# Residual block with pooling and gated convolution mixing, then a squared-ReLU MLP

A Trainium2 kernel in raw Bass, and a series of changes to it. Each change is traced through the code, then its result is given.

The kernel keeps the residual stream in SBUF as eight tiles of 128 rows and runs a mixing stage, a squared-ReLU MLP in chunks, and a final norm. PE transposes tiles and multiplies. ACT and DVE split each operand of `products` into a high and a low part, and `products` uses three matmuls. Up groups use PSUM banks 0 and 1, down groups banks 2 to 5, and tile transposes banks 6 and 7, with 0 and 1 added in norm 0. SP streams weights through four `raw` slots, and GpSimd applies the mixing gain to those of `w_in`. Explicit semaphores order the engines: counts such as `xt_ready`, `w_ready`, `up_done` and `bank_read` say which group of a fixed sequence is finished.

## The inputs

The reference program's inputs, by name, type and shape:

~~~text
x: float32 [1, 1024, 1024]
norm_mix_g: float32 [1, 1024]
w_in: float32 [1, 1024, 2048]
conv_w: float32 [1, 3, 512]
pool_w: float32 [1, 4, 128, 128]
pool_scale: float32 [1, 512]
w_out: float32 [1, 1024, 1024]
norm_mlp_g: float32 [1, 1024]
w_ff1: float32 [1, 1024, 4096]
w_ff2: float32 [1, 4096, 1024]
norm_final_g: float32 [1024]
~~~

## The kernel

This version passes the check below. Parts that the changes do not touch are left out, as marked.

~~~python
from contextlib import ExitStack
import concourse.bass as bass
from concourse import mybir
P = 128
T = 1024
D = 1024
HALF = 512
TILES = T // P
DB = D // P
KC = 4
D_FF = 4 * D
CHUNKS = D_FF // (KC * P)
CONV = 512
WINDOWS = (2, 4, 8, 16)
TAPS = 3
EPS = 1e-6
PAD = 16
STAGES = 4
UP_SLOTS = 2
MIX_UNITS = [("v", 0), ("v", 1), ("v", 2), ("v", 3), ("h", 0), ("pw", 0), ("c", 0), ("b", 0),
             ("h", 1), ("c", 1), ("b", 1), ("h", 2), ("c", 2), ("b", 2), ("h", 3), ("c", 3), ("b", 3)]
MIX_COLUMN = {"h": 0, "b": CONV, "c": 2 * CONV, "v": 3 * CONV}
MIX_LOADS = [("v", 0), ("v", 1), ("v", 2), ("out", 4), ("v", 3), ("out", 5), ("h", 0), ("out", 6),
# ... lines 24 to 26 left out
CHUNK_LOADS = [("ff1", 0), ("ff1", 1), ("ff2", 0), ("ff1", 2), ("ff2", 1), ("ff1", 3), ("ff2", 2), ("ff2", 3)]
N_MIX_LOADS = len(MIX_LOADS)
N_CHUNK_LOADS = len(CHUNK_LOADS)
assert N_CHUNK_LOADS % STAGES == 0
UP_BANKS, DOWN_BANKS = 2, 4
G_PAIR = 0
G_PW = 4
G_POOL = G_PW + 8
G_CONV = G_POOL + 16
G_MLP = G_CONV + 16
UP_ORDER = [u for u in MIX_UNITS if u not in (("v", 0), ("v", 1), ("pw", 0))]
S_MLP = 2 * len(UP_ORDER)
ORDER_FIRST = [(0, 0), (1, 0), (0, 1), (1, 1), (2, 0), (2, 1), (3, 0), (3, 1)]
ORDER_LATER = [(j, h) for j in range(KC) for h in range(2)]
LAST_OF_UNIT = {order_id: {j: max(i for i, (u, _) in enumerate(order) if u == j) for j in range(KC)}
                for order_id, order in (("first", ORDER_FIRST), ("later", ORDER_LATER))}
A_MLP = 16
N_CONV_BLOCKS = CONV // P
ROW_TAPS, ROW_SCALE, ROW_GAIN, N_ROWS = 0, 12, 16, 24
ROWS_BANK = 5
WARM_BANK = 4
WARM = (2, 0, 0, 0, 4)
def up_group(unit, half):
    return 2 * UP_ORDER.index(unit) + half
def load_number(c, pos):
    return N_MIX_LOADS + N_CHUNK_LOADS * c + pos
def build(nc, x, norm_mix_g, w_in, conv_w, pool_w, pool_scale, w_out, norm_mlp_g, w_ff1, w_ff2,
          norm_final_g, out):
    F32, F32R = mybir.dt.float32, mybir.dt.float32r
    ACT, ALU = mybir.ActivationFunctionType, mybir.AluOpType
# ... lines 57 to 60 left out
    with ExitStack() as ctx:
        def sb(name, shape, dt=F32):
            return ctx.enter_context(nc.sbuf_tensor(name, shape, dt))
        def sem(name):
            return ctx.enter_context(nc.semaphore(name))
# ... lines 66 to 71 left out
        down_lo = sb("down_lo", [P, KC, D], F32R)
        up_hi = sb("up_hi", [P, UP_SLOTS, D], F32R)
        up_lo = sb("up_lo", [P, UP_SLOTS, D], F32R)
        raw = sb("raw", [P, STAGES, D])
        scratch = sb("scratch", [P, 3, PAD + T])
        ident = sb("ident", [P, P])
        counts = sb("counts", [P, WINDOWS[-1]])
        head = sb("head", [P, WINDOWS[-1]])
        rows = sb("rows", [N_ROWS, P])
        cols = sb("cols", [P, N_ROWS])
        ones = sb("ones", [P, P])
        warm = sb("warm", [P, HALF])
        rstd_row = sb("rstd_row", [P, T])
        sumsq = sb("sumsq", [P, 2, 3 * TILES])
        half_mean = sb("half_mean", [P, 3 * TILES])
        meansq = sb("meansq", [P, 3 * TILES])
        root = sb("root", [P, 3 * TILES])
        guess = sb("guess", [P, 3 * TILES])
        newton = sb("newton", [P, 2, 3 * TILES])
        rstd = sb("rstd", [P, 3 * TILES])
        psum = [ctx.enter_context(nc.psum_tensor(f"bank{b}", [P, HALF], F32)) for b in range(8)]
        row = [scratch[:, i, PAD:PAD + T] for i in range(3)]
        gain = row[2]
        diagonal = row[2].rearrange("p (m t) -> p m t", t=P)
        x_landed = [sem(f"x_landed{m}") for m in range(TILES)]
        raw_landed = [sem(f"raw_landed{s}") for s in range(STAGES)]
        gain_landed, rows_landed, stored = sem("gain_landed"), sem("rows_landed"), sem("stored")
        ident_zeroed, ident_ready, consts_ready = sem("ident_zeroed"), sem("ident_ready"), sem("consts_ready")
        cols_transposed, cols_ready = sem("cols_transposed"), sem("cols_ready")
        ones_ready, w_gained = sem("ones_ready"), sem("w_gained")
        diagonal_ready, rstd_spread, rstd_row_ready = sem("diagonal_ready"), sem("rstd_spread"), sem("rstd_row_ready")
        squared, mean_ready, root_ready = sem("squared"), sem("mean_ready"), sem("root_ready")
        table_loaded = sem("table_loaded")
        squared_late = sem("squared_late")
        half_mean_ready, h_ready = sem("half_mean_ready"), sem("h_ready")
        newton_step, rstd_ready, normed = sem("newton_step"), sem("rstd_ready"), sem("normed")
        transposed, xt_hi_ready, xt_ready = sem("transposed"), sem("xt_hi_ready"), sem("xt_ready")
        w_hi_ready, w_ready = sem("w_hi_ready"), sem("w_ready")
        up_done, down_done = sem("up_done"), sem("down_done")
        bank_read = [sem(f"bank_read{b}") for b in range(UP_BANKS + DOWN_BANKS)]
        window_added, head_ready, pooled = sem("window_added"), sem("head_ready"), sem("pooled")
        u_hi_ready, u_ready = sem("u_hi_ready"), sem("u_ready")
        tap_done, y_ready = sem("tap_done"), sem("y_ready")
        squared_relu = sem("squared_relu")
        act_hi_ready, act_ready = sem("act_hi_ready"), sem("act_ready")
        def up_bank(s):
            return s % UP_BANKS
        def down_bank(g):
            return UP_BANKS + g % DOWN_BANKS
        def transpose_bank(norm, m, q):
            return (6, 7, 0, 1)[(2 * m + q) % 4] if norm == 0 else 6 + q
        def wait_group(eng, kind, base, step, c=0):
            eng.wait_ge(up_done if kind == "up" else down_done, base + 1 + step * c)
        def wait_bank_read(eng, kind, base, step, c=0):
            if kind == "up":
                i = base // UP_BANKS
                unit = UP_ORDER[i] if base < S_MLP else None
                gates = sum(u[0] == "b" for u in UP_ORDER[:i])
                if unit and unit[0] == "b":
                    eng.wait_ge(y_ready, 2 * unit[1] + base % 2 + 1)
                else:
                    eng.wait_ge(bank_read[up_bank(base)], i - gates + 1 + step // UP_BANKS * c)
            elif G_PW <= base < G_POOL:
                eng.wait_ge(act_ready, base - G_PW + 1)
            else:
                maps = 2 if base >= G_POOL else 0
                eng.wait_ge(bank_read[down_bank(base)], base // DOWN_BANKS - maps + 1 + step // DOWN_BANKS * c)
        def wait_unit(eng, unit):
            if unit == ("pw", 0):
                wait_group(eng, "down", G_PW + 7, 0)
            elif unit in UP_ORDER:
                wait_group(eng, "up", up_group(unit, 1), 0)
            else:
                wait_group(eng, "down", G_PAIR + 2 + unit[1], 0)
        def split_target(what, c, u=None):
            kind, j = what
            if kind in ("out", "ff2"):
                return down_hi[:, j % KC, :], down_lo[:, j % KC, :], D
            if kind == "ff1":
                slot = (len(MIX_UNITS) + j) % UP_SLOTS
            else:
                slot = MIX_UNITS.index(what) % UP_SLOTS
            width = KC * P if kind == "pw" else D
            return up_hi[:, slot, 0:width], up_lo[:, slot, 0:width], width
        block = ctx.enter_context(nc.Block())
        @block.sync
        def _(sp):
            def load(n0, per_chunk, what, c):
                kind, j = what
                slot = n0 % STAGES
                if n0 >= STAGES:
                    sp.wait_ge(w_ready, n0 - STAGES + 1 + per_chunk * c)
                dst = raw[:, slot, :]
                if kind == "out":
                    src = w_out[0, j * P:(j + 1) * P, :]
                elif kind == "ff2":
                    src = w_ff2[0, bass.ds(c * (KC * P) + j * P, P), :]
                elif kind == "ff1":
                    dst = dst.rearrange("p (k e) -> p k e", e=P)
                    src = w_ff1_cols[:, :, bass.ds(c * (KC * P) + j * P, P)]
                elif kind == "pw":
                    dst = dst[:, 0:KC * P].rearrange("p (g e) -> p g e", e=P)
                    src = pool_w[0].rearrange("g c e -> c g e")
                else:
                    e0 = MIX_COLUMN[kind] + j * P
                    dst = dst.rearrange("p (k e) -> p k e", e=P)
                    src = w_in_cols[:, :, e0:e0 + P]
                sp.dma_start(dst, src).then_inc(raw_landed[slot], 16)
            def load_gain(g):
                sp.dma_start(gain, g.partition_broadcast(P)).then_inc(gain_landed, 16)
            def load_tile(m):
                sp.dma_start(stream[:, m, :], x_tiles[m]).then_inc(x_landed[m], 16)
            load_tile(0)
            load(0, 0, MIX_LOADS[0], 0)
            for m in range(1, 5):
                load_tile(m)
            load(1, 0, MIX_LOADS[1], 0)
            for m in range(5, TILES):
                load_tile(m)
            for n in range(2, N_MIX_LOADS):
                load(n, 0, MIX_LOADS[n], 0)
                if MIX_LOADS[n] == ("c", 1):
                    sp.wait_ge(u_ready, KC)
                    load_gain(norm_mlp_g[0])
            for pos in range(N_CHUNK_LOADS):
                load(load_number(0, pos), 0, CHUNK_LOADS[pos], 0)
            sp.wait_ge(normed, TILES)
            load_gain(norm_final_g)
            with sp.Fori(1, CHUNKS) as c:
                for pos in range(N_CHUNK_LOADS):
                    load(load_number(0, pos), N_CHUNK_LOADS, CHUNK_LOADS[pos], c)
            for m in range(TILES - 1):
                sp.wait_ge(normed, TILES + 2 * m + 2)
                sp.dma_start(out_tiles[m], stream[:, m, :]).then_inc(stored, 16)
            for half in range(2):
                part = slice(half * HALF, (half + 1) * HALF)
                sp.wait_ge(normed, TILES + 2 * (TILES - 1) + half + 1)
                sp.dma_start(out_tiles[TILES - 1, :, part], stream[:, TILES - 1, part]).then_inc(stored, 16)
            sp.wait_ge(stored, 16 * (TILES + 1))
        @block.gpsimd
        def _(pool):
            nc.gpsimd.memset(ones[:, :], 1.0).then_inc(ones_ready, 1)
            nc.gpsimd.memset(warm[:, :], 0.0).then_inc(ones_ready, 1)
            nc.gpsimd.memset(ident[:, :], 0.0).then_inc(ident_zeroed, 1)
            pool.wait_ge(ident_zeroed, 1)
            nc.gpsimd.affine_select(out=ident[:, :], in_=ident[:, :], compare_op=ALU.not_equal, fill=1.0,
                                    base=0, pattern=[[-1, P]], channel_multiplier=1).then_inc(ident_ready, 1)
            nc.gpsimd.memset(scratch[:, :, 0:PAD], 0.0).then_inc(consts_ready, 1)
            for t in range(WINDOWS[-1]):
                nc.gpsimd.memset(counts[:, t:t + 1], 1.0 / (t + 1)).then_inc(consts_ready, 1)
            pool.wait_ge(cols_ready, 1)
            for n, (kind, _) in enumerate(MIX_LOADS):
                if kind in MIX_COLUMN:
                    pool.wait_ge(raw_landed[n % STAGES], 16 * (n // STAGES + 1))
                    block_k = raw[:, n % STAGES, :].rearrange("p (k e) -> p k e", e=P)
                    nc.gpsimd.tensor_tensor(block_k, block_k,
                                            cols[:, ROW_GAIN:ROW_GAIN + DB].unsqueeze(2).to_broadcast([P, DB, P]),
                                            ALU.mult).then_inc(w_gained, 1)
        N_CONSTS = 1 + WINDOWS[-1]
        @block.scalar
        def _(act):
            def split_hi(what, n0, per_chunk=0, c=0):
                hi, _, width = split_target(what, c)
                if what[0] in MIX_COLUMN:
                    act.wait_ge(w_gained, sum(kind in MIX_COLUMN for kind, _ in MIX_LOADS[:n0]) + 1)
                else:
                    act.wait_ge(raw_landed[n0 % STAGES], 16 * (n0 // STAGES + 1) + 16 * (per_chunk // STAGES) * c)
                nc.scalar.activation(hi, raw[:, n0 % STAGES, 0:width], ACT.Copy).then_inc(w_hi_ready, 1)
            def split_mix_hi(what):
                n = MIX_LOADS.index(what)
                if what[0] != "out":
                    u = MIX_UNITS.index(what)
                    if u >= UP_SLOTS:
                        wait_unit(act, MIX_UNITS[u - UP_SLOTS])
                elif what[1] < KC:
                    wait_group(act, "down", G_CONV - 1, 0)
                split_hi(what, n)
            def root_of_mean(q, at):
                act.wait_ge(mean_ready, q + 1)
                nc.scalar.activation(root[:, at], meansq[:, at], ACT.Sqrt).then_inc(root_ready, 1)
            def root_mean_square(norm, m):
                i = norm * TILES + m
                base = G_CONV if norm == 1 else G_MLP + 16 * (CHUNKS - 1)
                for half in range(2):
                    part = slice(half * HALF, (half + 1) * HALF)
                    wait_bank_read(act, "down", base + 2 * m + half, 0)
                    if norm == 1 and m >= 2:
                        act.wait_ge(transposed, 2 * TILES + 2 * (m - 1))
                    nc.scalar.activation(row[m % 2][:, part], stream[:, m, part], ACT.Square,
                                         accum_out=sumsq[:, half, i:i + 1]).then_inc(squared, 1)
                root_of_mean(i - TILES + 1, slice(i, i + 1))
            def transpose_hi(norm, m):
                for q in range(2):
                    n = 2 * (norm * TILES + m) + q
                    act.wait_ge(transposed, n + 1)
                    nc.scalar.activation(xt_hi[:, 4 * q:4 * q + 4, m * P:(m + 1) * P],
                                         psum[transpose_bank(norm, m, q)][:, :].rearrange(
                                             "p (k t) -> p k t", t=P),
                                         ACT.Copy).then_inc(xt_hi_ready, 1)
            def sum_of_squares(m):
                act.wait_ge(x_landed[m], 16)
                if m >= 2:
                    act.wait_ge(squared, m - 1)
                nc.scalar.activation(row[m % 2], stream[:, m, :], ACT.Square,
                                     accum_out=sumsq[:, 0, m:m + 1]).then_inc(squared, 1)
            act.wait_ge(ones_ready, 1)
            nc.scalar.activation(root[:, 0:1], ones[:, 0:1], ACT.Sqrt).then_inc(table_loaded, 1)
            act.dma_start(rows[ROW_GAIN:ROW_GAIN + DB, :],
                          norm_mix_g[0].rearrange("(k p) -> k p", p=P)).then_inc(rows_landed, 16)
            act.dma_start(rows[ROW_TAPS:ROW_TAPS + 12, :],
                          conv_w[0].rearrange("t (j p) -> (t j) p", p=P)).then_inc(rows_landed, 16)
            act.dma_start(rows[ROW_SCALE:ROW_SCALE + 4, :],
                          pool_scale[0].rearrange("(j p) -> j p", p=P)).then_inc(rows_landed, 16)
            transpose_hi(0, 0)
            act.wait_ge(cols_transposed, 1)
            nc.scalar.activation(cols[:, :], psum[ROWS_BANK][:, 0:N_ROWS], ACT.Copy).then_inc(cols_ready, 1)
            transpose_hi(0, 1)
            split_mix_hi(("v", 0))
            transpose_hi(0, 2)
            transpose_hi(0, 3)
            for m in range(4):
                sum_of_squares(m)
            transpose_hi(0, 4)
            split_mix_hi(("v", 1))
            act.wait_ge(table_loaded, 1)
            root_of_mean(0, slice(0, TILES))
            for m in range(5, TILES):
                transpose_hi(0, m)
            for half in range(2):
                act.wait_ge(rstd_spread, half + 1)
                nc.scalar.activation(rstd_row[:, half * HALF:(half + 1) * HALF], psum[6 + half][:, :],
                                     ACT.Copy).then_inc(rstd_row_ready, 1)
            split_mix_hi(("v", 2))
            for j in range(KC):
                if j >= 1:
# ... lines 307 to 342 left out
                    transpose_hi(1, m - 2)
            def relu(order, c, i):
                k, half = order[i]
                act.wait_ge(squared_relu, i - 1 + 8 * c) if not (isinstance(c, int) and c == 0 and i < 2) else None
                wait_group(act, "up", S_MLP + i, 8, c)
                r = row[0][:, (i % 2) * HALF:(i % 2 + 1) * HALF]
                nc.scalar.activation(r, psum[up_bank(i)][:, :], ACT.Relu).then_inc(bank_read[up_bank(i)], 1)
                wait_bank_read(act, "up", S_MLP + i, 8, c)
                nc.scalar.activation(act_hi[:, k, half * HALF:(half + 1) * HALF], r,
                                     ACT.Square).then_inc(act_hi_ready, 1)
            def split_ff1(j, c, order_id):
                wait_group(act, "up", S_MLP + LAST_OF_UNIT[order_id][j - 2], 8, c)
                pos = CHUNK_LOADS.index(("ff1", j))
                split_hi(("ff1", j), load_number(0, pos), N_CHUNK_LOADS, c)
            def split_ff2(k, c):
                pos = CHUNK_LOADS.index(("ff2", k))
                split_hi(("ff2", k), load_number(0, pos), N_CHUNK_LOADS, c)
            def split_next_ff1(c):
                for j in range(2):
                    wait_group(act, "up", S_MLP + LAST_OF_UNIT["later"][2 + j], 8, c)
                    split_hi(("ff1", j), load_number(1, j), N_CHUNK_LOADS, c)
            transpose_hi(1, TILES - 2)
# ... lines 365 to 400 left out
        def _(dve):
            def split_lo(what, n0, per_chunk=0, c=0):
                hi, lo, width = split_target(what, c)
                dve.wait_ge(w_hi_ready, n0 + 1 + per_chunk * c)
                nc.vector.tensor_tensor(lo, raw[:, n0 % STAGES, 0:width], hi.bitcast(F32),
                                        ALU.subtract).then_inc(w_ready, 1)
            def split_mix_lo(what):
                split_lo(what, MIX_LOADS.index(what))
            def reciprocal_root(q, at):
                dve.wait_ge(root_ready, q + 1)
                nc.vector.reciprocal(guess[:, at], root[:, at]).then_inc(newton_step, 1)
                dve.wait_ge(newton_step, 4 * q + 1)
                nc.vector.tensor_tensor(newton[:, 0, at], guess[:, at], guess[:, at],
# ... lines 414 to 422 left out
                                        ALU.mult).then_inc(rstd_ready, 1)
                dve.wait_ge(rstd_ready, q + 1)
            def normalise(norm, m):
                i = norm * TILES + m
                q = i - TILES + 1
                at = slice(i, i + 1)
                dve.wait_ge(squared, TILES // 2 + 2 * (q - 1) + 1)
                nc.vector.tensor_scalar(half_mean[:, at], sumsq[:, 0, at], 1.0 / D, EPS, ALU.mult,
                                        ALU.add).then_inc(half_mean_ready, 1)
                dve.wait_ge(half_mean_ready, q)
                dve.wait_ge(squared, TILES // 2 + 2 * (q - 1) + 2)
                nc.vector.scalar_tensor_tensor(meansq[:, at], sumsq[:, 1, at], 1.0 / D, half_mean[:, at],
                                               ALU.mult, ALU.add).then_inc(mean_ready, 1)
                reciprocal_root(q, at)
                if m == 0:
                    dve.wait_ge(gain_landed, 16 * norm)
                if norm == 1:
                    nc.vector.scalar_tensor_tensor(row[m % 2], stream[:, m, :], rstd[:, at], gain,
                                                   ALU.mult, ALU.mult).then_inc(normed, 1)
                else:
                    for half in range(2):
                        part = slice(half * HALF, (half + 1) * HALF)
                        nc.vector.scalar_tensor_tensor(stream[:, m, part], stream[:, m, part], rstd[:, at],
                                                       gain[:, part], ALU.mult, ALU.mult).then_inc(normed, 1)
            def transpose_lo(norm, m):
                for q in range(2):
                    n = 2 * (norm * TILES + m) + q
                    hi = xt_hi[:, 4 * q:4 * q + 4, m * P:(m + 1) * P]
                    dve.wait_ge(xt_hi_ready, n + 1)
                    nc.vector.tensor_tensor(xt_lo[:, 4 * q:4 * q + 4, m * P:(m + 1) * P],
                                            psum[transpose_bank(norm, m, q)][:, :].rearrange(
                                                "p (k t) -> p k t", t=P),
                                            hi.bitcast(F32), ALU.subtract).then_inc(xt_ready, 1)
            def add_group(base, i, c=0, first=False):
                g = base + i
                dst = stream[:, i // 2, (i % 2) * HALF:(i % 2 + 1) * HALF]
                if not first:
                    wait_bank_read(dve, "down", g - 16, 16, c)
                wait_group(dve, "down", g, 16, c)
                nc.vector.tensor_tensor(dst, psum[down_bank(g)][:, :], dst,
                                        ALU.add).then_inc(bank_read[down_bank(g)], 1)
            transpose_lo(0, 0)
            transpose_lo(0, 1)
# ... lines 466 to 472 left out
                nc.vector.tensor_tensor_reduce(out=row[2], in0=stream[:, m, :], in1=stream[:, m, :],
                                               scale=1.0, scalar=0.0, op0=ALU.mult, op1=ALU.add,
                                               accum_out=sumsq[:, 0, m:m + 1]).then_inc(squared_late, 1)
                if m == 5:
                    transpose_lo(0, 4)
                    split_mix_lo(("v", 1))
            dve.wait_ge(squared, 4)
            dve.wait_ge(squared_late, 4)
            nc.vector.tensor_scalar(meansq[:, 0:TILES], sumsq[:, 0, 0:TILES], 1.0 / D, EPS, ALU.mult,
                                    ALU.add).then_inc(mean_ready, 1)
            reciprocal_root(0, slice(0, TILES))
            dve.wait_ge(ident_ready, 1)
            for m in range(TILES):
                nc.vector.tensor_scalar(diagonal[:, m, :], ident[:, :], rstd[:, m:m + 1], None,
                                        ALU.mult).then_inc(diagonal_ready, 1)
            for m in range(5, TILES):
                transpose_lo(0, m)
            def from_psum(row_part, psum_part, rstd_part, done):
                nc.vector.tensor_tensor(row_part, psum_part, rstd_part, ALU.mult).then_inc(done, 1)
            split_mix_lo(("v", 2))
            dve.wait_ge(consts_ready, N_CONSTS)
            dve.wait_ge(rstd_row_ready, 2)
            added = 0
            for j in range(KC):
                w = WINDOWS[j]
                for half in range(2):
                    part = slice(half * HALF, (half + 1) * HALF)
                    kind, g = ("down", G_PAIR + 2 * half + j) if j < 2 else ("up", up_group(("v", j), half))
                    bank = down_bank(g) if j < 2 else up_bank(g)
                    wait_group(dve, kind, g, 0)
                    if j >= 1:
                        dve.wait_ge(pooled, j)
                    from_psum(row[0][:, part], psum[bank][:, :], rstd_row[:, part], bank_read[bank])
                for half in range(2):
                    if j < 2:
                        wait_bank_read(dve, "down", G_PAIR + 2 * half + j, 0)
                    else:
                        wait_bank_read(dve, "up", up_group(("v", j), half), 0)
                if j >= 1:
                    dve.wait_ge(u_ready, j)
# ... lines 513 to 538 left out
            for j in range(N_CONV_BLOCKS):
                for half in range(2):
# ... lines 541 to 544 left out
                    else:
                        dve.wait_ge(act_ready, 8 + 2 * j)
                    wait_group(dve, "up", s, 0)
                    from_psum(row[0][:, part], psum[up_bank(s)][:, :], rstd_row[:, part],
                              bank_read[up_bank(s)])
                for half in range(2):
                    part = slice(half * HALF, (half + 1) * HALF)
                    wait_bank_read(dve, "up", up_group(("h", j), half), 0)
                    nc.vector.tensor_tensor(row[0][:, part], row[0][:, part], rstd_row[:, part],
                                            ALU.mult).then_inc(h_ready, 1)
# ... lines 555 to 564 left out
                for half in range(2):
# ... lines 566 to 568 left out
                    if half == 0 and j >= 1:
                        dve.wait_ge(tap_done, 8 * j)
                    wait_group(dve, "up", s, 0)
                    nc.vector.tensor_tensor(row[1][:, part], psum[up_bank(s)][:, :], row[0][:, part],
                                            ALU.mult).then_inc(bank_read[up_bank(s)], 1)
                if j == 0:
                    for i in range(16):
# ... lines 576 to 582 left out
                for half in range(2):
                    part = slice(half * HALF, (half + 1) * HALF)
                    wait_bank_read(dve, "up", up_group(("c", j), half), 0)
                    for tap in range(TAPS):
                        lag = TAPS - 1 - tap
# ... lines 588 to 598 left out
                for half in range(2):
                    part = slice(half * HALF, (half + 1) * HALF)
                    s = up_group(("b", j), half)
                    dve.wait_ge(tap_done, 8 * j + 4 * half + 4)
                    wait_group(dve, "up", s, 0)
                    nc.vector.tensor_tensor(row[0][:, part], psum[up_bank(s)][:, :], row[0][:, part],
                                            ALU.mult).then_inc(y_ready, 1)
# ... lines 606 to 622 left out
            def square(order, c, i):
                k, half = order[i]
                part = slice(half * HALF, (half + 1) * HALF)
                side = slice((i % 2) * HALF, (i % 2 + 1) * HALF)
                wait_bank_read(dve, "up", S_MLP + i, 8, c)
                if not (isinstance(c, int) and c == 0 and i < 2):
                    dve.wait_ge(act_ready, A_MLP - 1 + i + 8 * c)
# ... lines 630 to 635 left out
            def split_chunk_lo(what, c):
                split_lo(what, load_number(0, CHUNK_LOADS.index(what)), N_CHUNK_LOADS, c)
# ... lines 638 to 652 left out
            def down(c):
                for i in range(16):
                    add_group(G_MLP, i, c)
                    if i in (2, 4):
                        j = i // 2 - 1
                        split_lo(("ff1", j), load_number(1, j), N_CHUNK_LOADS, c)
            def chunk(c):
                for j in range(KC):
                    if j in (1, 2):
                        split_chunk_lo(("ff1", j + 1), c)
                    split_chunk_lo(("ff2", j), c)
                    square(ORDER_LATER, c, 2 * j)
                    square(ORDER_LATER, c, 2 * j + 1)
# ... lines 666 to 675 left out
        def _(pe):
            def products(dst, stationary, moving, first, last):
                (s_hi, s_lo), (m_hi, m_lo) = stationary, moving
                nc.tensor.matmul(dst, s_hi, m_hi, start=first, stop=False)
                nc.tensor.matmul(dst, s_hi, m_lo, start=False, stop=False)
                return nc.tensor.matmul(dst, s_lo, m_hi, start=False, stop=last)
            def transpose_tile(norm, m):
                if norm == 0:
                    pe.wait_ge(x_landed[m], 16)
                else:
                    pe.wait_ge(normed, m + 1)
                for q in range(2):
                    n = 2 * (norm * TILES + m) + q
                    reuse = 4 if norm == 0 else 2
                    if n >= reuse:
                        pe.wait_ge(xt_ready, n - reuse + 1)
                    for k in range(4):
                        at = (4 * q + k) * P
                        src = stream[:, m, at:at + P] if norm == 0 else row[m % 2][:, at:at + P]
                        last = nc.tensor.transpose(psum[transpose_bank(norm, m, q)][:, k * P:(k + 1) * P],
                                                   src, ident[:, :])
                    last.then_inc(transposed, 1)
            def wait_bank_free(kind, base, step=0, c=0):
                banks = UP_BANKS if kind == "up" else DOWN_BANKS
                if base >= banks:
                    wait_bank_read(pe, kind, base - banks, step, c)
            def up_product(slot, half, bank, done, between={}):
                for k in range(DB):
                    if k in between:
                        between[k]()
                    cols_k = slice(k * P, (k + 1) * P)
                    part = slice(half * HALF, (half + 1) * HALF)
                    last = products(psum[bank][:, :],
                                    (up_hi[:, slot, cols_k], up_lo[:, slot, cols_k]),
                                    (xt_hi[:, k, part], xt_lo[:, k, part]), k == 0, k == DB - 1)
                last.then_inc(done, 1)
            def mix_up(unit, half):
                s = up_group(unit, half)
                if half == 0:
                    pe.wait_ge(w_ready, MIX_LOADS.index(unit) + 1)
                wait_bank_free("up", s)
                up_product(MIX_UNITS.index(unit) % UP_SLOTS, half, up_bank(s), up_done)
            def down_product(base, i, c, weight_load, act_base, positions):
                g, m, n = base + i, i // 2, i % 2
                wait_bank_free("down", g, 16, c)
                for k in range(KC):
                    if i == 0:
                        load0, per_chunk = weight_load(k)
                        pe.wait_ge(w_ready, load0 + 1 + per_chunk * c)
                    if i in (0, TILES):
                        pe.wait_ge(act_ready, act_base + positions[(k, i // TILES)] + 1 + 8 * c)
                    last = products(psum[down_bank(g)][:, :],
                                    (act_hi[:, k, m * P:(m + 1) * P], act_lo[:, k, m * P:(m + 1) * P]),
                                    (down_hi[:, k, n * HALF:(n + 1) * HALF],
                                     down_lo[:, k, n * HALF:(n + 1) * HALF]), k == 0, k == KC - 1)
                last.then_inc(down_done, 1)
            later = {kh: i for i, kh in enumerate(ORDER_LATER)}
            early = {kh: i for i, kh in enumerate(ORDER_FIRST)}
            def transpose_rows():
                pe.wait_ge(rows_landed, 48)
                nc.tensor.transpose(psum[ROWS_BANK][:, 0:N_ROWS], rows[:, :],
                                    ident[0:N_ROWS, 0:N_ROWS]).then_inc(cols_transposed, 1)
            def warm_up(n):
                for _ in range(n):
                    nc.tensor.matmul(psum[WARM_BANK][:, :], ones[:, :], warm[:, :], start=True, stop=True)
            pe.wait_ge(ones_ready, 2)
            warm_up(WARM[0])
            pe.wait_ge(ident_ready, 1)
            def pair(j, half, between={}):
                if half == 0:
                    pe.wait_ge(w_ready, MIX_LOADS.index(("v", j)) + 1)
                pe.wait_ge(xt_ready, 8 * (half + 1))
                up_product(j, half, down_bank(G_PAIR + 2 * half + j), down_done, between)
            def spread_rstd():
                pe.wait_ge(ones_ready, 1)
                pe.wait_ge(xt_ready, 2 * TILES)
                pe.wait_ge(diagonal_ready, TILES)
                for m in range(TILES):
                    last = nc.tensor.matmul(psum[6 + m // 4][:, (m % 4) * P:(m % 4 + 1) * P], ones[:, :],
                                            diagonal[:, m, :], start=True, stop=True)
                    if m % 4 == 3:
                        last.then_inc(rstd_spread, 1)
            for m in range(4):
                transpose_tile(0, m)
                if m == 0:
                    transpose_rows()
                warm_up(WARM[1 + m])
            pair(0, 0, {4: lambda: transpose_tile(0, 4)})
            transpose_tile(0, 5)
            pair(1, 0, {3: lambda: transpose_tile(0, 6), 6: lambda: transpose_tile(0, 7)})
            pair(0, 1, {4: spread_rstd})
            pe.wait_ge(cols_ready, 1)
            pair(1, 1)
            for unit in MIX_UNITS[2:5]:
                for half in range(2):
                    mix_up(unit, half)
            def pooling_maps(i0):
                slot = MIX_UNITS.index(("pw", 0)) % UP_SLOTS
                for i in range(i0, i0 + 4):
                    g, j, part = G_PW + i, i // 2, slice((i % 2) * HALF, (i % 2 + 1) * HALF)
                    wait_bank_free("down", g)
                    pe.wait_ge(u_ready, j + 1)
                    products(psum[down_bank(g)][:, :],
                             (up_hi[:, slot, j * P:(j + 1) * P], up_lo[:, slot, j * P:(j + 1) * P]),
                             (act_hi[:, j, part], act_lo[:, j, part]), True, True).then_inc(down_done, 1)
            pe.wait_ge(w_ready, MIX_LOADS.index(("pw", 0)) + 1)
            pooling_maps(0)
            mix_up(("c", 0), 0)
# ... lines 784 to 790 left out
            for m in range(TILES):
                for n in range(2):
                    down_product(G_CONV, 2 * m + n, 0, lambda k: (MIX_LOADS.index(("out", k)), 0), 8, later)
                if m >= 2:
                    transpose_tile(1, m - 2)
            def mlp_up(order, i, c, between={}):
                j, half = order[i]
                if (j, 0) == order[i]:
                    pos = CHUNK_LOADS.index(("ff1", j))
                    pe.wait_ge(w_ready, load_number(0, pos) + 1 + N_CHUNK_LOADS * c)
                wait_bank_free("up", S_MLP + i, 8, c)
                up_product((len(MIX_UNITS) + j) % UP_SLOTS, half, up_bank(i), up_done, between)
            def mlp_down(c, positions):
                for i in range(16):
                    down_product(G_MLP, i, c,
                                 lambda k: (load_number(0, CHUNK_LOADS.index(("ff2", k))), N_CHUNK_LOADS),
                                 A_MLP, positions)
            pe.wait_ge(xt_ready, 2 * TILES + 8)
            mlp_up(ORDER_FIRST, 0, 0, {4: lambda: transpose_tile(1, TILES - 2)})
            mlp_up(ORDER_FIRST, 1, 0, {1: lambda: transpose_tile(1, TILES - 1)})
            pe.wait_ge(xt_ready, 2 * TILES + 16)
            for i in range(2, 8):
                mlp_up(ORDER_FIRST, i, 0)
# ... lines 814 to 818 left out
_INS = ["x", "norm_mix_g", "w_in", "conv_w", "pool_w", "pool_scale", "w_out", "norm_mlp_g", "w_ff1", "w_ff2",
        "norm_final_g"]
def kernel(**inputs):
# ... lines 822 to 828 left out
    for name in _INS:
        a = _np.ascontiguousarray(inputs[name])
        arrays[f"in_{name}"] = a
        args.append(nc.dram_tensor(f"in_{name}", a.shape, _mybir.dt.from_np(a.dtype), kind="ExternalInput").ap())
    args.append(nc.dram_tensor("out_y", (1, T, D), _mybir.dt.float32, kind="ExternalOutput").ap())
# ... lines 834 to 837 left out
~~~

## The check

Each version is built for the chip and then run in the instruction-level simulator with its race detector on. The run must end, and the outputs must be finite and agree with the reference within bounds. A version can fail by a data race (a PSUM bank conflict among them), a semaphore race, a deadlock, NaN or inf, wrong values, a read of memory that it has not written, or a refusal by the build. The simulator fills memory that was never written with NaN and refuses most reads of bytes that still belong to an earlier tile.

## Change 1, to the kernel above

~~~diff
--- before.py
+++ after.py
@@ -108,14 +108,14 @@
         transposed, xt_hi_ready, xt_ready = sem("transposed"), sem("xt_hi_ready"), sem("xt_ready")
         w_hi_ready, w_ready = sem("w_hi_ready"), sem("w_ready")
         up_done, down_done = sem("up_done"), sem("down_done")
-        bank_read = [sem(f"bank_read{b}") for b in range(UP_BANKS + DOWN_BANKS)]
+        bank_read = [sem(f"bank_read{b}") for b in range(8)]
         window_added, head_ready, pooled = sem("window_added"), sem("head_ready"), sem("pooled")
         u_hi_ready, u_ready = sem("u_hi_ready"), sem("u_ready")
         tap_done, y_ready = sem("tap_done"), sem("y_ready")
         squared_relu = sem("squared_relu")
         act_hi_ready, act_ready = sem("act_hi_ready"), sem("act_ready")
         def up_bank(s):
-            return s % UP_BANKS
+            return (6 + s % UP_BANKS) if s // UP_BANKS == UP_ORDER.index(("v", 3)) else s % UP_BANKS
         def down_bank(g):
             return UP_BANKS + g % DOWN_BANKS
         def transpose_bank(norm, m, q):
@@ -126,8 +126,12 @@
             if kind == "up":
                 i = base // UP_BANKS
                 unit = UP_ORDER[i] if base < S_MLP else None
-                gates = sum(u[0] == "b" for u in UP_ORDER[:i])
-                if unit and unit[0] == "b":
+                if i > UP_ORDER.index(("v", 3)):
+                    i -= 1
+                gates = sum(u[0] == "b" for u in UP_ORDER[:base // UP_BANKS])
+                if unit == ("v", 3):
+                    eng.wait_ge(bank_read[up_bank(base)], 1)
+                elif unit and unit[0] == "b":
                     eng.wait_ge(y_ready, 2 * unit[1] + base % 2 + 1)
                 else:
                     eng.wait_ge(bank_read[up_bank(base)], i - gates + 1 + step // UP_BANKS * c)
@@ -293,9 +297,10 @@
                 sum_of_squares(m)
             transpose_hi(0, 4)
             split_mix_hi(("v", 1))
+            transpose_hi(0, 5)
             act.wait_ge(table_loaded, 1)
             root_of_mean(0, slice(0, TILES))
-            for m in range(5, TILES):
+            for m in range(6, TILES):
                 transpose_hi(0, m)
             for half in range(2):
                 act.wait_ge(rstd_spread, half + 1)
@@ -346,7 +351,7 @@
                 act.wait_ge(squared_relu, i - 1 + 8 * c) if not (isinstance(c, int) and c == 0 and i < 2) else None
                 wait_group(act, "up", S_MLP + i, 8, c)
                 r = row[0][:, (i % 2) * HALF:(i % 2 + 1) * HALF]
-                nc.scalar.activation(r, psum[up_bank(i)][:, :], ACT.Relu).then_inc(bank_read[up_bank(i)], 1)
+                nc.scalar.activation(r, psum[up_bank(S_MLP + i)][:, :], ACT.Relu).then_inc(bank_read[up_bank(S_MLP + i)], 1)
                 wait_bank_read(act, "up", S_MLP + i, 8, c)
                 nc.scalar.activation(act_hi[:, k, half * HALF:(half + 1) * HALF], r,
                                      ACT.Square).then_inc(act_hi_ready, 1)
@@ -476,6 +481,8 @@
                 if m == 5:
                     transpose_lo(0, 4)
                     split_mix_lo(("v", 1))
+                elif m == 6:
+                    transpose_lo(0, 5)
             dve.wait_ge(squared, 4)
             dve.wait_ge(squared_late, 4)
             nc.vector.tensor_scalar(meansq[:, 0:TILES], sumsq[:, 0, 0:TILES], 1.0 / D, EPS, ALU.mult,
@@ -485,7 +492,7 @@
             for m in range(TILES):
                 nc.vector.tensor_scalar(diagonal[:, m, :], ident[:, :], rstd[:, m:m + 1], None,
                                         ALU.mult).then_inc(diagonal_ready, 1)
-            for m in range(5, TILES):
+            for m in range(6, TILES):
                 transpose_lo(0, m)
             def from_psum(row_part, psum_part, rstd_part, done):
                 nc.vector.tensor_tensor(row_part, psum_part, rstd_part, ALU.mult).then_inc(done, 1)
@@ -697,7 +704,11 @@
                     last.then_inc(transposed, 1)
             def wait_bank_free(kind, base, step=0, c=0):
                 banks = UP_BANKS if kind == "up" else DOWN_BANKS
-                if base >= banks:
+                if kind == "up" and base < S_MLP and up_bank(base) >= 6:
+                    pe.wait_ge(rstd_row_ready, up_bank(base) - 5)
+                elif kind == "up" and base >= banks and up_bank(base - banks) != up_bank(base):
+                    wait_bank_read(pe, kind, base - 2 * banks, 0)
+                elif base >= banks:
                     wait_bank_read(pe, kind, base - banks, step, c)
             def up_product(slot, half, bank, done, between={}):
                 for k in range(DB):
~~~

The change moves the two ("v", 3) up groups to banks 6 and 7, adjusts the bank waits to match, and takes tile 5's split earlier on ACT and DVE. Two things are to be checked: whether bank_read counts in wait_bank_read match the reads each bank gets without ("v", 3), and whether mlp_up writes each group to the bank that relu reads.

`UP_ORDER` begins v2, v3, h0, so `UP_ORDER.index(("v", 3))` is 1 and only s = 2 and 3 belong to banks 6 and 7. The mixing reads that increment `bank_read[0]` are then v2, four h and four c groups, 9 in all; b groups increment `y_ready`. For h0, `wait_bank_read` asks for 2, which is v2 and h0. For base = 28 it has i = 13 and gates = 4 and asks for 10, the first `relu` read. The counts agree.

`mlp_up` hands `up_bank(i)` to `up_product`, with i from 0 to 7 and no `S_MLP` added. For i = 2 and 3, `s // UP_BANKS` is 1, so these products land in banks 6 and 7. `relu` reads `psum[up_bank(S_MLP + i)]`, which is bank 0 for 30 and bank 1 for 31.

`up_done` still reaches 31 and 32, so nothing blocks. Banks 0 and 1 still hold the groups i = 0 and 1, and `relu` uses them again: in the first chunk (0, 1) and (1, 1) take the values of (0, 0) and (1, 0). The output is wrong.

Verdict: it gives wrong values.

Result: the version gave wrong values.

~~~text
output 0 (1, 1024, 1024): relative error 4.332e-01 (under 2e-2 is asked for); farthest at (0, 597, 809): 1.3188093900680542 for -1.0073704719543457
~~~

## Change 2, to the kernel above

~~~diff
--- before.py
+++ after.py
@@ -108,14 +108,14 @@
         transposed, xt_hi_ready, xt_ready = sem("transposed"), sem("xt_hi_ready"), sem("xt_ready")
         w_hi_ready, w_ready = sem("w_hi_ready"), sem("w_ready")
         up_done, down_done = sem("up_done"), sem("down_done")
-        bank_read = [sem(f"bank_read{b}") for b in range(UP_BANKS + DOWN_BANKS)]
+        bank_read = [sem(f"bank_read{b}") for b in range(8)]
         window_added, head_ready, pooled = sem("window_added"), sem("head_ready"), sem("pooled")
         u_hi_ready, u_ready = sem("u_hi_ready"), sem("u_ready")
         tap_done, y_ready = sem("tap_done"), sem("y_ready")
         squared_relu = sem("squared_relu")
         act_hi_ready, act_ready = sem("act_hi_ready"), sem("act_ready")
         def up_bank(s):
-            return s % UP_BANKS
+            return (6 + s % UP_BANKS) if s // UP_BANKS == UP_ORDER.index(("v", 3)) else s % UP_BANKS
         def down_bank(g):
             return UP_BANKS + g % DOWN_BANKS
         def transpose_bank(norm, m, q):
@@ -126,8 +126,12 @@
             if kind == "up":
                 i = base // UP_BANKS
                 unit = UP_ORDER[i] if base < S_MLP else None
-                gates = sum(u[0] == "b" for u in UP_ORDER[:i])
-                if unit and unit[0] == "b":
+                if i > UP_ORDER.index(("v", 3)):
+                    i -= 1
+                gates = sum(u[0] == "b" for u in UP_ORDER[:base // UP_BANKS])
+                if unit == ("v", 3):
+                    eng.wait_ge(bank_read[up_bank(base)], 1)
+                elif unit and unit[0] == "b":
                     eng.wait_ge(y_ready, 2 * unit[1] + base % 2 + 1)
                 else:
                     eng.wait_ge(bank_read[up_bank(base)], i - gates + 1 + step // UP_BANKS * c)
@@ -293,10 +297,11 @@
                 sum_of_squares(m)
             transpose_hi(0, 4)
             split_mix_hi(("v", 1))
-            act.wait_ge(table_loaded, 1)
-            root_of_mean(0, slice(0, TILES))
             for m in range(5, TILES):
                 transpose_hi(0, m)
+            for m in range(3, TILES):
+                sum_of_squares(m)
+            root_of_mean(0, slice(0, TILES))
             for half in range(2):
                 act.wait_ge(rstd_spread, half + 1)
                 nc.scalar.activation(rstd_row[:, half * HALF:(half + 1) * HALF], psum[6 + half][:, :],
@@ -426,7 +431,7 @@
                 i = norm * TILES + m
                 q = i - TILES + 1
                 at = slice(i, i + 1)
-                dve.wait_ge(squared, TILES // 2 + 2 * (q - 1) + 1)
+                dve.wait_ge(squared, TILES + 2 * (q - 1) + 1)
                 nc.vector.tensor_scalar(half_mean[:, at], sumsq[:, 0, at], 1.0 / D, EPS, ALU.mult,
                                         ALU.add).then_inc(half_mean_ready, 1)
                 dve.wait_ge(half_mean_ready, q)
@@ -476,6 +481,8 @@
                 if m == 5:
                     transpose_lo(0, 4)
                     split_mix_lo(("v", 1))
+                elif m == 6:
+                    transpose_lo(0, 5)
             dve.wait_ge(squared, 4)
             dve.wait_ge(squared_late, 4)
             nc.vector.tensor_scalar(meansq[:, 0:TILES], sumsq[:, 0, 0:TILES], 1.0 / D, EPS, ALU.mult,
@@ -485,7 +492,7 @@
             for m in range(TILES):
                 nc.vector.tensor_scalar(diagonal[:, m, :], ident[:, :], rstd[:, m:m + 1], None,
                                         ALU.mult).then_inc(diagonal_ready, 1)
-            for m in range(5, TILES):
+            for m in range(6, TILES):
                 transpose_lo(0, m)
             def from_psum(row_part, psum_part, rstd_part, done):
                 nc.vector.tensor_tensor(row_part, psum_part, rstd_part, ALU.mult).then_inc(done, 1)
@@ -697,7 +704,11 @@
                     last.then_inc(transposed, 1)
             def wait_bank_free(kind, base, step=0, c=0):
                 banks = UP_BANKS if kind == "up" else DOWN_BANKS
-                if base >= banks:
+                if kind == "up" and base < S_MLP and up_bank(base) >= 6:
+                    pe.wait_ge(rstd_row_ready, up_bank(base) - 5)
+                elif kind == "up" and base >= banks and up_bank(base - banks) != up_bank(base):
+                    wait_bank_read(pe, kind, base - 2 * banks, 0)
+                elif base >= banks:
                     wait_bank_read(pe, kind, base - banks, step, c)
             def up_product(slot, half, bank, done, between={}):
                 for k in range(DB):
@@ -799,7 +810,7 @@
                     pos = CHUNK_LOADS.index(("ff1", j))
                     pe.wait_ge(w_ready, load_number(0, pos) + 1 + N_CHUNK_LOADS * c)
                 wait_bank_free("up", S_MLP + i, 8, c)
-                up_product((len(MIX_UNITS) + j) % UP_SLOTS, half, up_bank(i), up_done, between)
+                up_product((len(MIX_UNITS) + j) % UP_SLOTS, half, up_bank(S_MLP + i), up_done, between)
             def mlp_down(c, positions):
                 for i in range(16):
                     down_product(G_MLP, i, c,
~~~

The change moves the ("v", 3) up groups to banks 6 and 7, adds sum_of_squares calls on ACT before a later root_of_mean, and shifts one squared threshold. Two things are to be checked: whether relu reads the bank that mlp_up writes for each group, and whether every sumsq entry's writers are ordered with each other and with its readers through squared and squared_late.

`mlp_up` now writes `up_bank(S_MLP + i)`, bank 0 for i = 2. `relu` still reads `psum[up_bank(i)]`, and `up_bank(2)` is 6. That is a fault, but it belongs to the MLP, where group 2 lies behind the norm 1 transposes.

On ACT `for m in range(4)` stays and `for m in range(3, TILES)` is added, so `sumsq[:, 0, 3:4]` is written twice. DVE computes `meansq[:, 0:TILES]` from `sumsq[:, 0, 0:TILES]` after `dve.wait_ge(squared, 4)` and `dve.wait_ge(squared_late, 4)`; the first four ACT sums meet the former. The second m = 3 sum waits for `squared` at 2, already met.

What ACT knows of DVE at that point comes through `transposed` at 16. PE's last transpose waited for `xt_ready` at 12, which is `transpose_lo(0, 5)`, and DVE issues that before the `meansq` read. `mean_ready` is awaited only in `root_of_mean`, after the added loop. So ACT's second write of that `sumsq` column is unordered against DVE's read: a data race in norm 0, met well before any `relu`.

Verdict: it fails with a data race.

Result: the version failed with a data race.

~~~text
RaceCondition: Single-core race (core 0)
WRITE(sumsq) without proper synchronization with prior op READ(sumsq) which is DVE instruction #23, but this WRITE is only synchronized with DVE instructions through #20.
Prior Instruction I-883 : DVE TensorScalarPtr wait:S[squared_late]>=4 out=[dt.float32@meansq_set:[[24, 128], [1, 8]]] in=[dt.float32@sumsq_set:[[48, 128], [1, 8]], 0.0009765625, 0.000001] op0=AluOpType.mult reverse0=False op1=AluOpType.add reverse1=False apply_transpose=False is_tensor_scalar_addr=False is_scalar_tensor_tensor=False is_tensor_tensor_scan=False negate_second_output=False  update:S[mean_ready]++1
[cut]
~~~

## Change 3, to the kernel above

~~~diff
--- before.py
+++ after.py
@@ -45,7 +45,8 @@
 ROW_TAPS, ROW_SCALE, ROW_GAIN, N_ROWS = 0, 12, 16, 24
 ROWS_BANK = 5
 WARM_BANK = 4
-WARM = (2, 0, 0, 0, 4)
+WARM = (6, 1, 1, 1, 2)
+SPREAD_AT = 1
 def up_group(unit, half):
     return 2 * UP_ORDER.index(unit) + half
 def load_number(c, pos):
@@ -80,7 +81,6 @@
         rows = sb("rows", [N_ROWS, P])
         cols = sb("cols", [P, N_ROWS])
         ones = sb("ones", [P, P])
-        warm = sb("warm", [P, HALF])
         rstd_row = sb("rstd_row", [P, T])
         sumsq = sb("sumsq", [P, 2, 3 * TILES])
         half_mean = sb("half_mean", [P, 3 * TILES])
@@ -101,7 +101,6 @@
         ones_ready, w_gained = sem("ones_ready"), sem("w_gained")
         diagonal_ready, rstd_spread, rstd_row_ready = sem("diagonal_ready"), sem("rstd_spread"), sem("rstd_row_ready")
         squared, mean_ready, root_ready = sem("squared"), sem("mean_ready"), sem("root_ready")
-        table_loaded = sem("table_loaded")
         squared_late = sem("squared_late")
         half_mean_ready, h_ready = sem("half_mean_ready"), sem("h_ready")
         newton_step, rstd_ready, normed = sem("newton_step"), sem("rstd_ready"), sem("normed")
@@ -211,7 +210,6 @@
         @block.gpsimd
         def _(pool):
             nc.gpsimd.memset(ones[:, :], 1.0).then_inc(ones_ready, 1)
-            nc.gpsimd.memset(warm[:, :], 0.0).then_inc(ones_ready, 1)
             nc.gpsimd.memset(ident[:, :], 0.0).then_inc(ident_zeroed, 1)
             pool.wait_ge(ident_zeroed, 1)
             nc.gpsimd.affine_select(out=ident[:, :], in_=ident[:, :], compare_op=ALU.not_equal, fill=1.0,
@@ -274,8 +272,6 @@
                     act.wait_ge(squared, m - 1)
                 nc.scalar.activation(row[m % 2], stream[:, m, :], ACT.Square,
                                      accum_out=sumsq[:, 0, m:m + 1]).then_inc(squared, 1)
-            act.wait_ge(ones_ready, 1)
-            nc.scalar.activation(root[:, 0:1], ones[:, 0:1], ACT.Sqrt).then_inc(table_loaded, 1)
             act.dma_start(rows[ROW_GAIN:ROW_GAIN + DB, :],
                           norm_mix_g[0].rearrange("(k p) -> k p", p=P)).then_inc(rows_landed, 16)
             act.dma_start(rows[ROW_TAPS:ROW_TAPS + 12, :],
@@ -293,10 +289,9 @@
                 sum_of_squares(m)
             transpose_hi(0, 4)
             split_mix_hi(("v", 1))
-            act.wait_ge(table_loaded, 1)
-            root_of_mean(0, slice(0, TILES))
             for m in range(5, TILES):
                 transpose_hi(0, m)
+            root_of_mean(0, slice(0, TILES))
             for half in range(2):
                 act.wait_ge(rstd_spread, half + 1)
                 nc.scalar.activation(rstd_row[:, half * HALF:(half + 1) * HALF], psum[6 + half][:, :],
@@ -476,6 +471,8 @@
                 if m == 5:
                     transpose_lo(0, 4)
                     split_mix_lo(("v", 1))
+            for m in range(5, TILES):
+                transpose_lo(0, m)
             dve.wait_ge(squared, 4)
             dve.wait_ge(squared_late, 4)
             nc.vector.tensor_scalar(meansq[:, 0:TILES], sumsq[:, 0, 0:TILES], 1.0 / D, EPS, ALU.mult,
@@ -485,8 +482,6 @@
             for m in range(TILES):
                 nc.vector.tensor_scalar(diagonal[:, m, :], ident[:, :], rstd[:, m:m + 1], None,
                                         ALU.mult).then_inc(diagonal_ready, 1)
-            for m in range(5, TILES):
-                transpose_lo(0, m)
             def from_psum(row_part, psum_part, rstd_part, done):
                 nc.vector.tensor_tensor(row_part, psum_part, rstd_part, ALU.mult).then_inc(done, 1)
             split_mix_lo(("v", 2))
@@ -686,9 +681,8 @@
                     pe.wait_ge(normed, m + 1)
                 for q in range(2):
                     n = 2 * (norm * TILES + m) + q
-                    reuse = 4 if norm == 0 else 2
-                    if n >= reuse:
-                        pe.wait_ge(xt_ready, n - reuse + 1)
+                    if n >= 2:
+                        pe.wait_ge(xt_ready, n - 1)
                     for k in range(4):
                         at = (4 * q + k) * P
                         src = stream[:, m, at:at + P] if norm == 0 else row[m % 2][:, at:at + P]
@@ -737,10 +731,10 @@
                                     ident[0:N_ROWS, 0:N_ROWS]).then_inc(cols_transposed, 1)
             def warm_up(n):
                 for _ in range(n):
-                    nc.tensor.matmul(psum[WARM_BANK][:, :], ones[:, :], warm[:, :], start=True, stop=True)
-            pe.wait_ge(ones_ready, 2)
+                    nc.tensor.matmul(psum[WARM_BANK][:, 0:P], ones[:, :], ident[:, :], start=True, stop=True)
+            pe.wait_ge(ones_ready, 1)
+            pe.wait_ge(ident_ready, 1)
             warm_up(WARM[0])
-            pe.wait_ge(ident_ready, 1)
             def pair(j, half, between={}):
                 if half == 0:
                     pe.wait_ge(w_ready, MIX_LOADS.index(("v", j)) + 1)
@@ -763,9 +757,9 @@
             pair(0, 0, {4: lambda: transpose_tile(0, 4)})
             transpose_tile(0, 5)
             pair(1, 0, {3: lambda: transpose_tile(0, 6), 6: lambda: transpose_tile(0, 7)})
-            pair(0, 1, {4: spread_rstd})
+            pair(0, 1)
             pe.wait_ge(cols_ready, 1)
-            pair(1, 1)
+            pair(1, 1, {SPREAD_AT: spread_rstd})
             for unit in MIX_UNITS[2:5]:
                 for half in range(2):
                     mix_up(unit, half)
~~~

The change warms up with ones and ident, drops the early Sqrt, finishes the tile splits before root_of_mean, tightens the transpose reuse wait and moves spread_rstd into pair(1, 1). Two things are to be checked: whether every xt_ready wait in transpose_tile can be met in the new ACT and DVE order, and whether spread_rstd finds diagonal complete and banks 6 and 7 free.

For tile m, `transpose_tile` now waits for `xt_ready` at 2m - 1 and 2m, the split of tile m - 1. Tile 5 needs 10, tile 6 needs 12 and tile 7 needs 14. ACT runs `transpose_hi(0, m)` for 5 to 7 before `root_of_mean`, and DVE runs `transpose_lo(0, m)` for 5 to 7 before `meansq`. No tile split of norm 0 stands behind the root, and each needs from PE only its own tile's transpose. `pair(1, 0)` needs `w_ready` at 2, and both v1 splits precede those of tile 5.

`spread_rstd` waits for `diagonal_ready` at 8. DVE reaches that through `root_ready`, and ACT's `root_of_mean` needs no more from PE than `transposed` at 16, issued in `pair(1, 0)`; blocking in `pair(1, 1)` holds up nothing that it waits for. Banks 6 and 7 were last used by groups 12 and 13, and `xt_ready` at 16 covers both.

`pair(1, 1)` accumulates in bank 5. By the PSUM page of the Trainium skill a starting matmul clears flags in its own bank only, so the interleaved writes to 6 and 7 leave that sum intact.

Verdict: it passes the check.

Result: the version passed the check.

## Change 4, on top of change 3

~~~diff
--- before.py
+++ after.py
@@ -291,6 +291,8 @@
             split_mix_hi(("v", 1))
             for m in range(5, TILES):
                 transpose_hi(0, m)
+            for m in range(3, TILES):
+                sum_of_squares(m)
             root_of_mean(0, slice(0, TILES))
             for half in range(2):
                 act.wait_ge(rstd_spread, half + 1)
@@ -681,8 +683,9 @@
                     pe.wait_ge(normed, m + 1)
                 for q in range(2):
                     n = 2 * (norm * TILES + m) + q
-                    if n >= 2:
-                        pe.wait_ge(xt_ready, n - 1)
+                    reuse = 4 if norm == 0 else 2
+                    if n >= reuse:
+                        pe.wait_ge(xt_ready, n - reuse + 1)
                     for k in range(4):
                         at = (4 * q + k) * P
                         src = stream[:, m, at:at + P] if norm == 0 else row[m % 2][:, at:at + P]
~~~

The change adds sum_of_squares for tiles 3 to 7 on ACT before root_of_mean and lets norm 0 transposes wait four groups back instead of two. Two things are to be checked: whether each sumsq column is written by one engine or by ordered writers before meansq reads it, and whether the squared counts awaited in normalise still stand for root_mean_square's own writes.

ACT's `for m in range(4)` and the added `for m in range(3, TILES)` both write `sumsq` column 3. DVE's `meansq` read waits only for `squared` at 4 and `squared_late` at 4, so it is ordered with none of the added writes.

`normalise` at q = 1 waits for `squared` at 5 and 6, yet 4 + 5 = 9 sums now precede the first increment of `root_mean_square`. Those counts no longer stand for its writes, so this is a second fault.

`sum_of_squares` also writes `row[m % 2]` in `scratch` and waits for `squared` at m - 1. The added m = 3 sum is the fifth increment and writes `row[1]`. The m = 5 sum writes `row[1]` too and waits for 4, which the first four sums had met. ACT's wait for `transposed` at 16 leads through `xt_ready` at 12 back to `transpose_hi(0, 5)`, before the added loop. So two ACT writes of one row are unordered: a data race. Once the added loop runs, it needs no other engine's progress, while the `meansq` read stands behind DVE's splits of tiles 5 to 7 and `normalise` belongs to norm 1.

Verdict: it fails with a data race.

Result: the version failed with a data race.

~~~text
RaceCondition: Single-core race (core 0)
WRITE(scratch) without proper synchronization with prior op WRITE(scratch) which is Activation instruction #27, but this WRITE is only synchronized with Activation instructions through #22.
Prior Instruction I-331 : ACT Activation wait:S[squared]>=2 out=[dt.float32@scratch_set+1056:[[3120, 128], [1, 1024]], dt.float32@sumsq_set+3:[[48, 128], [1, 1]]] in=[dt.float32@stream_set+3072:[[8192, 128], [1, 1024]], 0, 1, 0] func=ActivationFunctionType.Square  update:S[squared]++1
Current Instruction I-337 : ACT Activation wait:S[squared]>=4 out=[dt.float32@scratch_set+1056:[[3120, 128], [1, 1024]], dt.float32@sumsq_set+5:[[48, 128], [1, 1]]] in=[dt.float32@stream_set+5120:[[8192, 128], [1, 1024]], 0, 1, 0] func=ActivationFunctionType.Square  update:S[squared]++1
~~~

## Change 5, on top of change 3

~~~diff
--- before.py
+++ after.py
@@ -681,8 +681,9 @@
                     pe.wait_ge(normed, m + 1)
                 for q in range(2):
                     n = 2 * (norm * TILES + m) + q
-                    if n >= 2:
-                        pe.wait_ge(xt_ready, n - 1)
+                    reuse = 4 if norm == 0 else 2
+                    if n >= reuse:
+                        pe.wait_ge(xt_ready, n - reuse + 1)
                     for k in range(4):
                         at = (4 * q + k) * P
                         src = stream[:, m, at:at + P] if norm == 0 else row[m % 2][:, at:at + P]
~~~

The change makes transpose_tile wait on the xt_ready count of four groups back for norm 0, keeping two groups back for norm 1. Two things are to be checked: whether that xt_ready count covers both the ACT and DVE reads of the same transpose_bank in norm 0, and whether the first norm 1 transposes find banks 6 and 7 fully read.

Norm 0 takes its bank from `(6, 7, 0, 1)[(2 * m + q) % 4]`, so group n reuses the bank of group n - 4. The wait asks for `xt_ready` at n - 3, which means groups 0 to n - 4 are split. `xt_ready` is incremented by DVE's subtract, which itself reads the bank and stands behind `dve.wait_ge(xt_hi_ready, n + 1)`, the count of ACT's copy out of the same bank. One count covers both readers. Group 14, in bank 0, asks for 11, the split of group 10; ACT and DVE issue that split before the root and `meansq`, so the wait can be met.

In norm 1, groups 16 and 17 take banks 6 and 7 and ask for 15 and 16; the last norm 0 users, 12 and 13, gave counts 13 and 14. `spread_rstd` filled those banks in between. PE's `mix_up` of v3 waits for DVE's read of v2, which stands behind `dve.wait_ge(rstd_row_ready, 2)`, so ACT's copies out of 6 and 7 are finished. Groups 18 and 19 ask for 17 and 18, the previous users of their banks.

Verdict: it passes the check.

Result: the version passed the check.

## Change 6, to the kernel above

~~~diff
--- before.py
+++ after.py
@@ -108,14 +108,14 @@
         transposed, xt_hi_ready, xt_ready = sem("transposed"), sem("xt_hi_ready"), sem("xt_ready")
         w_hi_ready, w_ready = sem("w_hi_ready"), sem("w_ready")
         up_done, down_done = sem("up_done"), sem("down_done")
-        bank_read = [sem(f"bank_read{b}") for b in range(UP_BANKS + DOWN_BANKS)]
+        bank_read = [sem(f"bank_read{b}") for b in range(8)]
         window_added, head_ready, pooled = sem("window_added"), sem("head_ready"), sem("pooled")
         u_hi_ready, u_ready = sem("u_hi_ready"), sem("u_ready")
         tap_done, y_ready = sem("tap_done"), sem("y_ready")
         squared_relu = sem("squared_relu")
         act_hi_ready, act_ready = sem("act_hi_ready"), sem("act_ready")
         def up_bank(s):
-            return s % UP_BANKS
+            return (6 + s % UP_BANKS) if s // UP_BANKS == UP_ORDER.index(("v", 3)) else s % UP_BANKS
         def down_bank(g):
             return UP_BANKS + g % DOWN_BANKS
         def transpose_bank(norm, m, q):
@@ -126,8 +126,12 @@
             if kind == "up":
                 i = base // UP_BANKS
                 unit = UP_ORDER[i] if base < S_MLP else None
-                gates = sum(u[0] == "b" for u in UP_ORDER[:i])
-                if unit and unit[0] == "b":
+                if i > UP_ORDER.index(("v", 3)):
+                    i -= 1
+                gates = sum(u[0] == "b" for u in UP_ORDER[:base // UP_BANKS])
+                if unit == ("v", 3):
+                    eng.wait_ge(bank_read[up_bank(base)], 1)
+                elif unit and unit[0] == "b":
                     eng.wait_ge(y_ready, 2 * unit[1] + base % 2 + 1)
                 else:
                     eng.wait_ge(bank_read[up_bank(base)], i - gates + 1 + step // UP_BANKS * c)
@@ -293,9 +297,10 @@
                 sum_of_squares(m)
             transpose_hi(0, 4)
             split_mix_hi(("v", 1))
+            transpose_hi(0, 5)
             act.wait_ge(table_loaded, 1)
             root_of_mean(0, slice(0, TILES))
-            for m in range(5, TILES):
+            for m in range(6, TILES):
                 transpose_hi(0, m)
             for half in range(2):
                 act.wait_ge(rstd_spread, half + 1)
@@ -346,7 +351,7 @@
                 act.wait_ge(squared_relu, i - 1 + 8 * c) if not (isinstance(c, int) and c == 0 and i < 2) else None
                 wait_group(act, "up", S_MLP + i, 8, c)
                 r = row[0][:, (i % 2) * HALF:(i % 2 + 1) * HALF]
-                nc.scalar.activation(r, psum[up_bank(i)][:, :], ACT.Relu).then_inc(bank_read[up_bank(i)], 1)
+                nc.scalar.activation(r, psum[up_bank(S_MLP + i)][:, :], ACT.Relu).then_inc(bank_read[up_bank(S_MLP + i)], 1)
                 wait_bank_read(act, "up", S_MLP + i, 8, c)
                 nc.scalar.activation(act_hi[:, k, half * HALF:(half + 1) * HALF], r,
                                      ACT.Square).then_inc(act_hi_ready, 1)
@@ -476,6 +481,8 @@
                 if m == 5:
                     transpose_lo(0, 4)
                     split_mix_lo(("v", 1))
+                elif m == 6:
+                    transpose_lo(0, 5)
             dve.wait_ge(squared, 4)
             dve.wait_ge(squared_late, 4)
             nc.vector.tensor_scalar(meansq[:, 0:TILES], sumsq[:, 0, 0:TILES], 1.0 / D, EPS, ALU.mult,
@@ -485,7 +492,7 @@
             for m in range(TILES):
                 nc.vector.tensor_scalar(diagonal[:, m, :], ident[:, :], rstd[:, m:m + 1], None,
                                         ALU.mult).then_inc(diagonal_ready, 1)
-            for m in range(5, TILES):
+            for m in range(6, TILES):
                 transpose_lo(0, m)
             def from_psum(row_part, psum_part, rstd_part, done):
                 nc.vector.tensor_tensor(row_part, psum_part, rstd_part, ALU.mult).then_inc(done, 1)
@@ -697,7 +704,11 @@
                     last.then_inc(transposed, 1)
             def wait_bank_free(kind, base, step=0, c=0):
                 banks = UP_BANKS if kind == "up" else DOWN_BANKS
-                if base >= banks:
+                if kind == "up" and base < S_MLP and up_bank(base) >= 6:
+                    pe.wait_ge(rstd_row_ready, up_bank(base) - 5)
+                elif kind == "up" and base >= banks and up_bank(base - banks) != up_bank(base):
+                    wait_bank_read(pe, kind, base - 2 * banks, 0)
+                elif base >= banks:
                     wait_bank_read(pe, kind, base - banks, step, c)
             def up_product(slot, half, bank, done, between={}):
                 for k in range(DB):
@@ -799,7 +810,7 @@
                     pos = CHUNK_LOADS.index(("ff1", j))
                     pe.wait_ge(w_ready, load_number(0, pos) + 1 + N_CHUNK_LOADS * c)
                 wait_bank_free("up", S_MLP + i, 8, c)
-                up_product((len(MIX_UNITS) + j) % UP_SLOTS, half, up_bank(i), up_done, between)
+                up_product((len(MIX_UNITS) + j) % UP_SLOTS, half, up_bank(S_MLP + i), up_done, between)
             def mlp_down(c, positions):
                 for i in range(16):
                     down_product(G_MLP, i, c,
~~~

The change moves the ("v", 3) up groups to banks 6 and 7, with adjusted waits and matching bank lookups in relu and mlp_up, and takes tile 5's split earlier. Two things are to be checked: whether banks 6 and 7 pass from rstd_row's reads to ("v", 3) and on to norm 1 transposes in order, and whether wait_bank_read's counts match the increments of bank_read.

ACT copies `psum[6 + half]` into `rstd_row` and increments `rstd_row_ready`. PE's v3 groups wait for `up_bank(base) - 5`, which is 1 for bank 6 and 2 for bank 7, so each write follows that bank's copy. DVE reads v3 with increments on `bank_read[6]` and `bank_read[7]` and waits for both before the convolution loop. There its h0 read takes `bank_read[0]` to 2, and PE waits for that before `mix_up(("c", 0), 0)`. The norm 1 transposes come later on PE, so they find both banks read.

Without v3, bank 0 gets increments from v2, four h and four c groups. `wait_bank_read` asks for 1 at v2, 2 at h0, 3 at c0 and, with one gate, 4 at h1. For base = 28 it asks for 13 - 4 + 1 = 10, `relu`'s first. `mlp_up` and `relu` both use `up_bank(S_MLP + i)`, which is i % 2.

The earlier tile 5 split needs `transposed` at 12. PE issues that before `pair(1, 0)`, and `xt_ready` still counts tiles in order.

Verdict: it passes the check.

Result: the version passed the check.
